# A change to a kernel

A Trainium2 kernel in Tile. Each change is traced through the code before it is run; then its result is given, and at the end why.

## The inputs

From the reference program:

~~~python
D_MODEL = 1024
BATCH = 1
SEQ = 512
DEPTH = 2
CHUNK = 64
N_A = DEPTH // 2
N_B = DEPTH - N_A
HGRN_EXPAND = 128
HGRN_HEADS = D_MODEL // 128
HGRN_FDIM = HGRN_HEADS * HGRN_EXPAND
HGRN_VDIM = D_MODEL // HGRN_HEADS
DIFF_HEADS = D_MODEL // 128
DIFF_HEAD_DIM = D_MODEL // DIFF_HEADS // 2
Q_BLOCK = 128
REL_BUCKETS = 32
REL_MAX_DIST = 128
D_FF = 4 * D_MODEL
EPS = 1e-6
NEG_INF = -1e30
kernel_name = "yoco_hgrn2_diffattn_trunk"
_drawn_inputs = setup_inputs
def setup_inputs(seed: int = 0) -> dict:
    key = jax.random.key(seed)
    ks = jax.random.split(key, 24)
    D = D_MODEL
    def w(k, shape, fan_in):
        return jax.random.normal(k, shape, jnp.float32) * fan_in ** -0.5
    def gain(k, shape):
        return 1.0 + 0.05 * jax.random.normal(k, shape, jnp.float32)
    return {
        "x": jax.random.normal(ks[0], (BATCH, SEQ, D), jnp.float32),
        "a_norm_pre": gain(ks[1], (N_A, D)),
        "a_norm_post": gain(ks[2], (N_A, D)),
        "a_w_in": w(ks[3], (N_A, D, 2 * HGRN_FDIM + 2 * D), D),
        "a_lb": 0.1 * jax.random.normal(ks[4], (N_A, HGRN_FDIM), jnp.float32),
        "a_gate_norm": gain(ks[5], (N_A, HGRN_VDIM)),
        "a_w_out": w(ks[6], (N_A, D, D), D),
        "kv_norm": gain(ks[7], (D,)),
        "w_kv": w(ks[8], (D, 2 * D), D),
        "b_norm_pre": gain(ks[9], (N_B, D)),
        "b_norm_post": gain(ks[10], (N_B, D)),
        "b_w_q": w(ks[11], (N_B, D, D), D),
        "b_lambda": 0.1 * jax.random.normal(ks[12], (N_B, 4, DIFF_HEAD_DIM), jnp.float32),
        "b_subln": gain(ks[13], (N_B, 2 * DIFF_HEAD_DIM)),
        "b_w_out": w(ks[14], (N_B, D, D), D),
        "rel_bias": 0.2 * jax.random.normal(ks[15], (REL_BUCKETS, 2 * DIFF_HEADS), jnp.float32),
        "mlp_norm_pre": gain(ks[16], (DEPTH, D)),
        "mlp_norm_post": gain(ks[17], (DEPTH, D)),
        "mlp_w_up": w(ks[18], (DEPTH, D, D_FF), D),
        "mlp_w_down": w(ks[19], (DEPTH, D_FF, D), D_FF),
    }
def setup_inputs(seed=0):
    import zlib
    import numpy as np
    out = dict(_drawn_inputs(seed))
    spreads = {}
    factors = {'b_norm_pre': 4.135}
    for name, (base, spread) in spreads.items():
        noise = np.random.default_rng([zlib.crc32(name.encode()), seed]).standard_normal(out[name].shape)
        drawn = base * np.exp(spread * noise) if base else spread * noise
        out[name] = __import__('jax').numpy.asarray(drawn.astype(out[name].dtype))
    for name, factor in factors.items():
        out[name] = (out[name] * factor).astype(out[name].dtype)
    return out
~~~

## The kernel

This version passes the check below. Parts that the changes do not touch are left out, as marked.

~~~python
import math
from contextlib import ExitStack, nullcontext
from itertools import chain
import concourse.bass as bass
import concourse.tile as tile
from concourse import mybir
from concourse._compat import with_exitstack
F32 = mybir.dt.float32
F32R = mybir.dt.float32r
I32 = mybir.dt.int32
U8 = mybir.dt.uint8
AF = mybir.ActivationFunctionType
ALU = mybir.AluOpType
AX = mybir.AxisListType
P = 128
D = 1024
S = 512
NH = 8
EPS = 1e-6
LAM_INIT = 0.8 - 0.6 * math.exp(-0.3 * 1)
LEVELS = (1, 2, 4, 8, 16, 32)
NB = 640
NREP = 32
CHAIN_AHEAD = 300
W_XSUM, W_XRSTD = 14.5, 6.3
W_POST, W_POST_LAST = 4.0, 3.4
W_NEW, W_NEWSUM, W_RSTD = 5.8, 9.7, 4.5
W_GATE_FIRST, W_GATE, W_LEVEL = 10.0, 5.7, 2.15
W_KEYS, W_STATE = 1.5, 0.8
W_HEAD, W_HEAD_LAST, W_STORE = 11.7, 9.0, 5.5
W_QK, W_NEXT, W_P, W_PER_TILE, W_PT = 3.6, 0.94, 5.0, 0.66, 2.5
G_APRE, G_APOST, G_KV, G_BPRE, G_BPOST = 0, 8, 16, 24, 32
G_MPRE, G_MPOST = (40, 48), (56, 64)
G_LB, G_GATE, G_SUB = 72, 80, 81
G_N = 82
class Plan:
    def __init__(self, tc):
        self.tc, self.t, self.chains, self.done = tc, 0.0, [], set()
    def spawn(self, gen, delay=0.0):
        self.chains.append([self.t + delay, None, gen])
    def until(self, *keys):
        return lambda: all(k in self.done for k in keys)
    def _step(self, c):
        try:
            r = next(c[2])
        except StopIteration:
            return False
        c[0], c[1] = (self.t, r) if callable(r) else (self.t + (r or 0.0), None)
        return True
    def run(self, main):
        m = [0.0, None, main]
        while m or self.chains:
            for c in self.chains:
                if c[0] <= self.t and (c[1] is None or c[1]()):
                    with self.tc.high_priority(offset=CHAIN_AHEAD):
                        if not self._step(c):
                            self.chains.remove(c)
                    break
            else:
                if m and m[0] <= self.t and (m[1] is None or m[1]()):
                    if not self._step(m):
                        m = None
# ... lines 63 to 68 left out
def trunk_kernel(ctx: ExitStack, tc: tile.TileContext, x_t, w_qf, w_g, w_gs, w_i, w_is, w_ao, w_kv, w_q, w_bo, w_up, w_us, w_dn,
                 gains, lam_p, rel, onehot, ident_d, mask_d, out_t):
    nc = tc.nc
    PSUM = bass.MemoryType.PSUM
    cp = ctx.enter_context(tc.tile_pool(name="cp", bufs=1))
    wp = ctx.enter_context(tc.tile_pool(name="wp", bufs=1))
    pm = ctx.enter_context(tc.tile_pool(name="pm", bufs=1, space=PSUM))
    dr = ctx.enter_context(tc.tile_pool(name="dr", bufs=1, space=bass.MemoryType.DRAM))
    def mmt(name):
        return pm.tile([P, 512], F32, tag="mm", name=name, bufs=4)
    def smt(name):
        return pm.tile([P, 512], F32, tag="sm", name=name, bufs=4)
    v, a, g = nc.vector, nc.scalar, nc.gpsimd
    plan = Plan(tc)
    done, until, spawn = plan.done.add, plan.until, plan.spawn
    class pe:
        @staticmethod
        def matmul(out, lhsT, rhs, **kw):
            n, m = rhs.free_size(), lhsT.free_size()
            load = 0.107 * m / P
            plan.t += 0.0025 + (max(n / 2400, load) if lhsT.dtype == F32R else max(4 * n / 2400, 2 * load))
            nc.tensor.matmul(out, lhsT, rhs, **kw)
        @staticmethod
        def transpose(out, in_, identity):
            plan.t += 0.109
            nc.tensor.transpose(out, in_, identity)
    xhi = [cp.tile([P, 2, S], F32R, name=f"xhi{i}") for i in range(4)]
    xlo = [cp.tile([P, 2, S], F32R, name=f"xlo{i}") for i in range(4)]
    xraw = [cp.tile([P, 2, S], F32, tag=f"uhi{i}", name=f"xraw{i}", bufs=1) for i in range(4)]
    uhi = [cp.tile([P, 2, S], F32R, tag=f"uhi{i}", name=f"uhi{i}", bufs=1) for i in range(4)]
    sums = [cp.tile([P, 4, 256], F32, tag=f"ulo{i}", name=f"sums{i}", bufs=1) for i in (1, 2)]
    ulo = [cp.tile([P, 2, S], F32R, tag=f"ulo{i}", name=f"ulo{i}", bufs=1) for i in range(4)]
    res = [x_t.rearrange("(k p) t -> p k t", p=P)[:, :, lo:hi] for lo, hi in ((0, 256), (256, 512))]
    gn = cp.tile([P, G_N], F32, name="gn")
    a.dma_start(gn, gains)
    ident = cp.tile([P, P], F32, name="ident")
    mask = cp.tile([P, len(LEVELS), 64], U8, name="mask")
    onesd = cp.tile([P, P], F32, name="onesd")
    v.memset(onesd, 1.0 / D)
    ones1 = cp.tile([P, P], F32, name="ones1")
    v.memset(ones1, 1.0)
    lb = cp.tile([P, NH], F32, name="lb")
    oml = cp.tile([P, NH], F32, name="oml")
    rb = cp.tile([P, S], F32, name="rb")
    rcol = cp.tile([P, 4], F32, name="rcol")
    nrcol = cp.tile([P, 4], F32, name="nrcol")
    ea = rb
    gnh = cp.tile([P, G_N], F32, name="gnh")
    v.tensor_scalar(gnh, gn, -0.5, None, op0=ALU.mult)
    epsc = cp.tile([P, 1], F32, name="epsc")
    v.memset(epsc, EPS)
    eps15 = cp.tile([P, 1], F32, name="eps15")
    v.memset(eps15, EPS ** 1.5)
    nlam = cp.tile([P, 1], F32, name="nlam")
    subg = cp.tile([P, 1], F32, name="subg")
    bias_dr = dr.tile([16, NREP, NB], F32, name="bias_dr")
    def fetch_w(src, ncols, pr, name, pieces=1):
        per = 1024 // ncols
        raw = wp.tile([P, per, ncols], F32, tag="raw", name=f"raw_{name}_{pr}", bufs=4)
        n = per // pieces
        for i in range(pieces):
            nc.sync.dma_start(raw[:, i * n:(i + 1) * n, :], src[:, per * pr + i * n:per * pr + (i + 1) * n, :])
        return raw
    last_split, marks = [], {}
    def split_w(raw, gain, pr, name):
        per, ncols = raw.shape[1:]
        hi = wp.tile([P, per, ncols], F32R, tag="whi", name=f"whi_{name}_{pr}", bufs=8)
        lo = wp.tile([P, per, ncols], F32R, tag="wlo", name=f"wlo_{name}_{pr}", bufs=8)
        if gain is None:
            last_split[:] = [a.activation(hi, raw, AF.Copy)]
            v.tensor_tensor(lo, raw, hi.bitcast(F32), op=ALU.subtract)
        elif gain.shape[1] == 1:
            a.activation(hi, raw, AF.Copy, scale=gain)
            v.scalar_tensor_tensor(lo, raw, gain, hi.bitcast(F32), op0=ALU.mult, op1=ALU.subtract)
# ... lines 143 to 149 left out
    def split_d(raw, src, name):
        n, ncols = raw.shape[1:]
        hi = wp.tile([P, n, ncols], F32R, tag="whi", name=f"whi_{name}", bufs=8)
        lo = wp.tile([P, n, ncols], F32R, tag="wlo", name=f"wlo_{name}", bufs=8)
        a.activation(lo, raw, AF.Copy, scale=-1.0)
        a.activation(hi, raw, AF.Copy)
        g.dma_start(lo, src.bitcast(F32R), accum_op=ALU.add)
        return [(hi[:, j, :], lo[:, j, :]) for j in range(n)]
    def split_b(raw, name):
        n, ncols = raw.shape[1:]
        hi = wp.tile([P, n, ncols], F32R, tag="whi", name=f"whi_{name}", bufs=8)
        lo = wp.tile([P, n, ncols], F32R, tag="wlo", name=f"wlo_{name}", bufs=8)
        a.activation(hi, raw, AF.Copy)
        v.tensor_tensor(lo, raw, hi.bitcast(F32), op=ALU.subtract)
        return [(hi[:, i, :], lo[:, i, :]) for i in range(n)]
    def split_halves(src, name, aside):
        if not aside:
            return load_w(src, 256, None, name)
        out = []
        for pr in range(2):
            out += split_d(fetch_w(src, 256, pr, name), src[:, 4 * pr:4 * pr + 4, :], f"{name}_{pr}")
        return out
    def xpart(j, n):
        lo, hi = halves[n]
        return [(xhi[r][:, j, lo:hi], xlo[r][:, j, lo:hi]) for r in range(4)]
    def load_w(src, ncols, gain, name):
        out = []
        for pr in range(ncols // 128):
            out += split_w(fetch_w(src, ncols, pr, name), gain, pr, name)
        return out
    def mm3(ps, lh, ll, rh, rl, start, stop, sk=False):
        pe.matmul(ps, lh, rh, start=start, stop=False, skip_group_check=sk)
        pe.matmul(ps, lh, rl, start=False, stop=False, skip_group_check=sk)
        pe.matmul(ps, ll, rh, start=False, stop=stop, skip_group_check=sk)
    def wmm(ps, wt, kt, c0, xh, xl, lo, hi, start, stop, sk=False):
        wh, wl = wt[kt]
        j = kt % 2
        mm3(ps, wh[:, c0:c0 + P], wl[:, c0:c0 + P], xh[kt // 2][:, j, lo:hi], xl[kt // 2][:, j, lo:hi], start, stop, sk)
    def xmm(ps, wt, kt, ncols, t0, start, stop):
        wh, wl = wt[kt]
        j = kt % 2
        mm3(ps, xhi[kt // 2][:, j, t0:t0 + P], xlo[kt // 2][:, j, t0:t0 + P], wh[:, :ncols], wl[:, :ncols], start, stop)
    def rsqrt_col(ms, add, out, scale=1.0, aside=False):
        n = ms.shape[1]
        x = cp.tile([P, 4], F32, tag="nx", name="nx", bufs=4)[:, :n]
        t = cp.tile([P, 4], F32, tag="nt", name="nt", bufs=4)[:, :n]
        if isinstance(add, float):
            v.tensor_scalar(x, ms, scale, add, op0=ALU.mult, op1=ALU.add)
        else:
# ... lines 199 to 210 left out
    def mean_cols(parts, n, ones):
        ps = smt("ps_mc")[:, :n // P]
        for t in range(n // P):
            for i, sq in enumerate(parts):
                pe.matmul(ps[:, t:t + 1], sq[:, t * P:(t + 1) * P], ones[:, 0:1], start=(i == 0), stop=(i == len(parts) - 1))
        return ps
    def col(name):
        return cp.tile([P, 4], F32, tag="ny", name=name, bufs=6)
    halves = ((0, 256), (256, 512))
    def mean_rows(parts, n, first=1.0):
        ps = smt("ps_mr")[:, :n]
        if first != 1.0:
            a.activation(parts[0], parts[0], AF.Copy, scale=first)
        for i, sq in enumerate(parts):
            pe.matmul(ps, onesd, sq, start=(i == 0), stop=(i == len(parts) - 1))
        return ps
    def rsqrt_rows(tmp, ms, add):
        n = ms.shape[1]
        y, t = tmp
        if add is None:
            a.activation(y, ms, AF.Ln, bias=epsc)
        elif isinstance(add, float):
            x = ms
            a.activation(y, x, AF.Ln)
        else:
            x = add
            v.tensor_tensor(x, ms, add, op=ALU.add)
            a.activation(y, x, AF.Ln)
        a.activation(y, y, AF.Exp, scale=-0.5)
        if add is None:
            v.scalar_tensor_tensor(t, ms, EPS, y, op0=ALU.add, op1=ALU.mult)
        else:
            v.tensor_tensor(t, x, y, op=ALU.mult)
        v.tensor_tensor(t, t, y, op=ALU.mult)
        v.scalar_tensor_tensor(y, t, -3.0, y, op0=ALU.add, op1=ALU.mult)
        return y
    def bounds(pool, ps_list, zacc, h, gpost, eab, want, name, gpre=None):
        lo, hi = halves[h]
        n = hi - lo
        xhs = [xhi[pr][:, :, lo:hi] for pr in range(4)]
        xls = [xlo[pr][:, :, lo:hi] for pr in range(4)]
        rst = pool.tile([P, 8, n], F32, tag="big", name=f"rs_{name}{h}", bufs=3)
        tmp = pool.tile([P, 4, 2, n], F32, tag="big", name=f"ss_{name}{h}", bufs=3)
        rs = [rst[:, 2 * pr:2 * pr + 2, :] for pr in range(4)]
        for pr in range(4):
            g.dma_start(rs[pr], res[h][:, 2 * pr:2 * pr + 2, :])
        if want != "out":
            res[h] = dr.tile([P, 8, n], F32, name=f"res_{name}{h}")
        def sums(src, nm, last=None):
            acc = tmp[:, 0]
            for pr in range(4):
                sq = acc if pr == 0 else tmp[:, 1 + pr % 2]
                if pr == 3 and last:
                    for j in range(2):
                        a.activation(sq[:, j, :], src(pr, j), AF.Square)
                        last(pr, j)
                        if j == 0:
                            v.tensor_tensor(acc[:, 0, :], acc[:, 0, :], sq[:, 0, :], op=ALU.add)
# ... lines 269 to 279 left out
        def ps_of(pr, j):
            return ps_list[4] if h == 1 and pr == 3 and j == 1 else ps_list[pr][:, j]
        zs = [zacc[:, 2 * pr:2 * pr + 2, lo:hi] for pr in range(4)]
        if gpre is None:
            def src(pr, j):
                v.tensor_tensor(zs[pr][:, j], ps_of(pr, j), zs[pr][:, j], op=ALU.add)
                return zs[pr][:, j]
        else:
            def src(pr, j):
                a.activation(zs[pr][:, j], ps_of(pr, j), AF.Copy)
                return zs[pr][:, j]
        def early(pr, j):
            kt = gpost + 2 * pr + j
            if want == "out":
                a.activation(zs[pr][:, j, :], zs[pr][:, j, :], AF.Copy, scale=gnh[:, kt:kt + 1])
        parts = sums(src, "p", early if h == 1 else None)
        yield W_POST if h == 0 else W_POST_LAST
        tmps = tmp[:, 3, 0], tmp[:, 3, 1]
        if h == 1 and want == "out":
            s = rsqrt_rows(tmps, mean_rows([eab[:, lo:hi]] + parts, n, D / P), 0.0)
        else:
            s = rsqrt_rows(tmps, mean_rows(parts, n), None if eab is None else eab[:, lo:hi])
        def new(pr, _):
            t = zs[pr]
            if h == 1 and want == "out":
                v.tensor_tensor(t, t, s.unsqueeze(1).to_broadcast([P, 2, n]), op=ALU.mult)
            else:
                for j in range(2):
                    kt = gpost + 2 * pr + j
                    v.scalar_tensor_tensor(t[:, j, :], t[:, j, :], gnh[:, kt:kt + 1], s, op0=ALU.mult, op1=ALU.mult)
            r = rs[pr]
            v.tensor_tensor(r, t, r, op=ALU.add)
            if want == "out":
                nc.sync.dma_start(out_t.rearrange("(k p) t -> p k t", p=P)[:, 2 * pr:2 * pr + 2, lo:hi], r)
                return
# ... lines 315 to 321 left out
            return r
        if want == "out":
            for pr in range(4):
                new(pr, None)
            done(("out", h))
            return
        parts = sums(new, "n")
        yield W_NEW
        done(("x", name, h))
        yield W_NEWSUM
        ms = mean_rows(parts, n)
        if want == "ea":
            a.activation(ea[:, lo:hi], ms, AF.Square, scale=math.sqrt(EPS), bias=eps15)
        else:
            s = rsqrt_rows((tmp[:, 3, 0], tmp[:, 3, 1]), ms, None)
            a.activation(rb[:, lo:hi], s, AF.Copy, scale=-0.5)
            yield W_RSTD
            pc = smt("ps_rc")
            for i in range(n // P):
                pe.matmul(pc[:, i:i + 1], rb[0:1, lo + i * P:lo + (i + 1) * P], ones1[0:1, 0:1], start=True, stop=True)
            v.tensor_copy(rcol[:, lo // P:hi // P], pc[:, :n // P])
        done(("r", name, h))
    def by_halves(wt, xh, xl, name, before_last=()):
        for h, (lo, hi) in enumerate(halves):
            banks = [mmt(f"{name}_h{h}_{i}") for i in range(4)]
            views = [b.rearrange("p (j t) -> p j t", j=2) for b in banks]
            if h == 1:
                views.append(smt(f"{name}_last")[:, 0:256])
            if h == 0:
                for kt in range(8):
                    if kt in dict(before_last):
                        yield dict(before_last)[kt]
                    for n in range(8):
                        wmm(views[n // 2][:, n % 2, :], wt[n // 4], kt, (n % 4) * P, xh, xl, lo, hi,
                            kt == 0 and n % 2 == 0, kt == 7, True)
                        yield 0
            else:
                for n in range(8):
                    ps = views[4] if n == 7 else views[n // 2][:, n % 2, :]
                    for kt in range(8):
                        wmm(ps, wt[n // 4], kt, (n % 4) * P, xh, xl, lo, hi, kt == 0, kt == 7)
                        yield 0
            yield views
    def load_both(srcs, gain, name, after=None):
        wt = [[], []]
        for pr in range(4):
            with tc.issue_after(after.ins) if after is not None and pr >= 2 else nullcontext():
                for i in range(2):
                    wt[i] += split_w(fetch_w(srcs[i], 512, pr, f"{name}{i}"), gain, pr, f"{name}{i}")
        return wt
    def out_proj(wsrc, gain, name, before_last):
        wt = load_both(wsrc, gain, name)
        return by_halves(wt, uhi, ulo, name, before_last)
    def block(pool, proj, gpost, name, layer, want):
        gpre = gn[:, G_MPRE[layer]:G_MPRE[layer] + 8]
        zacc = pool.tile([P, 8, S], F32, name=f"zacc{layer}")
        pool.tile([P, 48], F32, name=f"room{layer}")
        last_u = []
        h = 0
        for r in proj:
            if isinstance(r, list):
                spawn(bounds(pool, r, zacc, h, gpost, None, "ea", name, gpre), 0.3)
                h += 1
            else:
                yield r
        def split_u(ps, pr, lo, hi, n):
            r = pool.tile([P, 2, S], F32, tag="r", name=n, bufs=2)[:, :, 0:hi - lo]
            a.activation(r, ps, AF.Relu)
            keep_u(r, pr, lo, hi)
        def keep_u(r, pr, lo, hi):
            a.activation(r, r, AF.Square)
            last_u[:] = [a.activation(uhi[pr][:, :, lo:hi], r, AF.Copy)]
            v.tensor_tensor(ulo[pr][:, :, lo:hi], r, uhi[pr][:, :, lo:hi].bitcast(F32), op=ALU.subtract)
        zb = zacc.rearrange("p (r j) t -> p r j t", j=2)
        b11, b12, b21, b22 = [zb[:, :, j, lo:hi] for j in range(2) for lo, hi in halves]
        def sums_x():
            parts = []
            for n, (out, in0, in1) in enumerate(((b11, b11, b12), (b12, b22, b12), (b22, b11, b22), (b21, b22, b21))):
# ... lines 400 to 403 left out
                if n < 3:
                    t = pool.tile([P, 2, 4, 256], F32R, tag="big", name=f"t{layer}_{n}", bufs=3)
# ... lines 406 to 415 left out
        class Pair:
            def __init__(self, q, p, ts):
                self.p, self.nm, ws = p, f"{layer}_{q}_{p}", w_us[layer, q - 1]
                self.t1, self.t3, self.t2, self.t4 = ts
                def raw(n):
                    return wp.tile([P, 2, 512], F32, tag="raw", name=f"raw_{n}{self.nm}", bufs=4)
# ... lines 422 to 438 left out
                self.r = pool.tile([P, 2, S], F32, tag="r", name=f"r{self.nm}", bufs=2)
            def prod(self, ps, w, b, first):
                for k in range(4):
                    mm3(ps, w[0][:, k * P:(k + 1) * P], w[1][:, k * P:(k + 1) * P], *b[k], first and k == 0, k == 3, True)
                    yield 0
            def keep(self, ps, name):
                t = pool.tile([P, 256], F32, tag="ev", name=f"{name}{self.nm}", bufs=4)
                a.activation(t, ps, AF.Copy)
                return t
            def begin(self):
                yield from self.prod(self.x, self.a11, xpart(0, 0), True)
                self.p1 = self.keep(self.x, "p1")
                yield from self.prod(self.z, self.s1, self.t1, True)
                self.p5 = self.keep(self.z, "p5")
            def go_on(self, alone):
                yield from self.prod(self.x, self.s2, self.t2, False)
                u2 = self.keep(self.x, "u2")
                yield from self.prod(self.y, self.a12, xpart(1, 0), True)
                v.tensor_tensor(self.r[:, 0, 0:256], self.y, self.p1, op=ALU.add)
                if alone:
                    yield from self.seventh()
                yield from self.prod(self.z, self.s4, xpart(1, 1), False)
                v.tensor_tensor(self.r[:, 0, 256:512], self.z, u2, op=ALU.add)
                a.activation(self.r[:, 0, :], self.r[:, 0, :], AF.Relu)
                if not alone:
                    yield from self.seventh()
            def seventh(self):
                c22 = self.r[:, 1, 256:512]
                yield from self.prod(self.x, self.s3, self.t3, False)
                v.tensor_tensor(c22, self.x, self.p5, op=ALU.add)
                a.activation(c22, c22, AF.Relu, scale=-1.0)
            def end(self):
                yield from self.prod(self.x, self.a22, self.t4, False)
                a.activation(self.r[:, 1, 0:256], self.x, AF.Relu, scale=-1.0)
                keep_u(self.r, self.p, 0, S)
        def up_pairs(q, ts):
            one = Pair(q, 0, ts)
            yield from one.begin()
            for p in range(1, 5):
                yield from one.go_on(p == 4)
                if p < 4:
                    other = Pair(q, p, ts)
                    yield from other.begin()
                yield from one.end()
                one = other
        for q in range(4):
            if q == 0:
                wt = [load_w(w_up[layer, i], 512, None, f"up{layer}_{i}") for i in range(2)]
                for h, (lo, hi) in enumerate(halves):
                    yield until(("x", name, h))
                    for pr in range(4):
                        ps = mmt(f"up{layer}_{h}_{pr}").rearrange("p (j t) -> p j t", j=2)
                        for j in range(2):
                            n = 2 * pr + j
                            for kt in range(8):
                                wmm(ps[:, j, :], wt[n // 4], kt, (n % 4) * P, xhi, xlo, lo, hi, kt == 0, kt == 7)
                                yield 0
                        split_u(ps, pr, lo, hi, f"r{layer}_{h}_{pr}")
                ts = sums_x()
            else:
                yield from up_pairs(q, ts)
            if q < 3:
                for i in range(2):
                    wt = load_w(w_dn[layer, q, i], 512, None, f"dn{layer}_{q}_{i}")
                    pss = [mmt(f"dn{layer}_{q}_{i}_{n4}") for n4 in range(4)]
# ... lines 504 to 507 left out
                    for kt, n4 in order:
                        wmm(pss[n4], wt, kt, n4 * P, uhi, ulo, 0, S, kt == 0, kt == 7)
                        if kt == 7:
                            n = 4 * i + n4
# ... lines 512 to 517 left out
            else:
                wt = load_both(w_dn[layer, q], None, f"dn{layer}_{q}_", last_u[0])
                h = 0
                for r in by_halves(wt, uhi, ulo, f"dn{layer}"):
                    if isinstance(r, list):
                        spawn(bounds(pool, r, zacc, h, G_MPOST[layer], ea, want, f"m{layer}"), 0.3)
                        h += 1
                    else:
                        yield r
    def head_norm(pool, po, add, name, last):
        os = pool.tile([P, 4, P], F32, tag="os", name=f"os_{name}", bufs=2)
# ... lines 529 to 540 left out
        for c in range(4):
            pe.transpose(pt[:, c * P:(c + 1) * P], os[:, c, :], ident)
        yield pt
    def store_u(h, src):
        oh = uhi[h // 2][:, h % 2, :]
        a.activation(oh, src, AF.Copy)
        v.tensor_tensor(ulo[h // 2][:, h % 2, :], src, oh.bitcast(F32), op=ALU.subtract)
    def first_loads(hp):
        gain = gn[:, G_APRE:G_APRE + 8]
        xv = x_t.rearrange("(k p) t -> p k t", p=P)
        xs = [xraw[kt // 2][:, kt % 2, :] for kt in range(8)]
        ws = [wp.tile([P, 4, 256], F32, tag="raw", name=f"raw_qf0_{i}", bufs=4) for i in range(2)]
        parts = [[wp.tile([P, 4, 256], F32R, tag=t, name=f"{t}_qf0_{i}", bufs=8) for t in ("whi", "wlo")] for i in range(2)]
        w0 = [(parts[kt // 4][0][:, kt % 4, :], parts[kt // 4][1][:, kt % 4, :]) for kt in range(8)]
        def split_w0(k0, k1):
            i, lo = divmod(k0, 4)
            sl = slice(lo, lo + k1 - k0)
            a.activation(parts[i][0][:, sl, :], ws[i][:, sl, :], AF.Copy)
            v.tensor_tensor(parts[i][1][:, sl, :], ws[i][:, sl, :], parts[i][0][:, sl, :].bitcast(F32), op=ALU.subtract)
        def fetch_w0(k0):
            i, lo = divmod(k0, 4)
            nc.sync.dma_start(ws[i][:, lo:lo + 2, :], w_qf[0][:, k0:k0 + 2, :])
# ... lines 563 to 565 left out
        for pr in (1, 2, 3):
            fetch_w0(2 * pr)
            nc.sync.dma_start(xraw[pr], xv[:, 2 * pr:2 * pr + 2, :])
        nc.sync.dma_start(ident, ident_d)
        maskf = hp.tile([P, len(LEVELS), 64], F32, tag="os", name="maskf", bufs=2)
        nc.sync.dma_start(maskf, mask_d)
        for kt in range(8):
            if kt > 0 and kt % 2 == 0:
                split_w0(kt, kt + 2)
            xh, xl = xhi[kt // 2][:, kt % 2], xlo[kt // 2][:, kt % 2]
            a.activation(xh, xs[kt], AF.Copy, scale=gain[:, kt:kt + 1])
            v.scalar_tensor_tensor(xl, xs[kt], gain[:, kt:kt + 1], xh.bitcast(F32), op0=ALU.mult, op1=ALU.subtract)
# ... lines 578 to 580 left out
    def squares(hp, xs):
        sq = [hp.tile([P, 2, S], F32, tag="vt", name=f"sqx{pr}", bufs=3) for pr in range(4)]
        with tc.issue_after(last_split[0].ins):
            for pr in range(4):
                a.activation(sq[pr], xraw[pr], AF.Square)
        for pr in range(1, 4):
            v.tensor_tensor(sq[0], sq[0], sq[pr], op=ALU.add)
        return sq[0]
    def block_sums(xs, ts):
        gain = gn[:, G_APRE:G_APRE + 8]
        e, f = sums
        def copies(r):
            for n, t in enumerate((e, f)):
                a.activation(t[:, r], xs[2 * r][:, n * 256:n * 256 + 256], AF.Copy, scale=gain[:, 2 * r:2 * r + 1])
        def split(src, sign, n):
            if n < 3:
                hi, lo = [wp.tile([P, 4, 256], F32R, tag=t, name=f"{t}_x{n}", bufs=8) for t in ("whi", "wlo")]
            else:
                hi, lo = [u[3].rearrange("p j (r t) -> p (j r) t", r=2) for u in (uhi, ulo)]
            a.activation(hi, src, AF.Copy, scale=sign)
            if sign > 0:
                v.tensor_tensor(lo, src, hi.bitcast(F32), op=ALU.subtract)
            else:
                v.scalar_tensor_tensor(lo, src, -1.0, hi.bitcast(F32), op0=ALU.mult, op1=ALU.subtract)
            ts.append([(hi[:, r, :], lo[:, r, :]) for r in range(4)])
        def odd(n, out, op):
            for r in range(4):
                v.scalar_tensor_tensor(out[:, r], xs[2 * r + 1][:, n * 256:n * 256 + 256], gain[:, 2 * r + 1:2 * r + 2],
                                       out[:, r], op0=ALU.mult, op1=op)
# ... lines 610 to 623 left out
    def start(hp, xs, maskf):
        lbe = cp.tile([P, NH], F32, name="lbe")
        lbz = cp.tile([P, NH], F32, name="lbz")
        alb = gn[:, G_LB:G_LB + NH]
        v.tensor_tensor(lbe, alb, alb, op=ALU.subtract)
        a.activation(lbe, lbe, AF.Exp)
        v.reciprocal(lbz, lbe)
        v.tensor_tensor(lbe, lbe, lbz, op=ALU.mult)
        v.tensor_tensor(lb, lbe, lbe, op=ALU.subtract)
        v.tensor_scalar(oml, lb, -1.0, 1.0, op0=ALU.mult, op1=ALU.add)
        v.tensor_copy(mask, maskf)
        yield until("w1")
        ssum = squares(hp, xs)
        yield W_XSUM
        rsqrt_col(mean_cols([ssum[:, j, :] for j in range(2)], S, onesd), EPS, rcol, aside=True)
        v.tensor_scalar(nrcol, rcol, -1.0, None, op0=ALU.mult)
        done("rcol")
        dg = hp.tile([P, 4, P], F32, tag="os", name="dg", bufs=2)
        v.tensor_tensor(dg, ident.unsqueeze(1).to_broadcast([P, 4, P]), rcol.unsqueeze(2).to_broadcast([P, 4, P]), op=ALU.mult)
        yield W_XRSTD
        ps = smt("ps_sp")
        pe.matmul(ps, ones1, dg.rearrange("p c t -> p (c t)"), start=True, stop=True)
        v.tensor_copy(rb, ps)
        done("rb")
    def params(hp):
        lp = hp.tile([1, 256], F32, name="lp")
        a.dma_start(lp, lam_p)
        lpv = lp.rearrange("p (a b d) -> p a b d", a=2, b=2)
        pr_ = lpv[:, :, 0, :]
        v.tensor_tensor(pr_, pr_, lpv[:, :, 1, :], op=ALU.mult)
        l2 = hp.tile([1, 2], F32, name="l2")
        v.tensor_reduce(l2, pr_, axis=AX.X, op=ALU.add)
        a.activation(l2, l2, AF.Exp)
        l1 = hp.tile([1, 1], F32, name="l1")
        v.tensor_tensor(l1, l2[:, 0:1], l2[:, 1:2], op=ALU.subtract)
        v.tensor_scalar(l1, l1, LAM_INIT, -1.0, op0=ALU.add, op1=ALU.mult)
        yield 15.0
        psl = smt("psl")
        pe.matmul(psl[:, 0:1], ones1[0:1, :], l1, start=True, stop=True)
        v.tensor_copy(nlam, psl[:, 0:1])
        v.tensor_scalar(subg, gn[:, G_SUB:G_SUB + 1], 1.0 - LAM_INIT, None, op0=ALU.mult)
        relt = hp.tile([32, 16], F32, name="relt")
        a.dma_start(relt, rel)
        tb = hp.tile([P, NB], F32, name="tb")
        oht, bw = tb[0:32], tb[64:80]
        a.dma_start(oht, onehot)
        for c0, c1 in ((0, 512), (512, NB)):
            psb = smt(f"psb{c0}")
            pe.matmul(psb[:16, :c1 - c0], relt, oht[:, c0:c1], start=True, stop=True)
            v.tensor_copy(bw[:, c0:c1], psb[:16, :c1 - c0])
        nc.gpsimd.dma_start(bias_dr, bw.unsqueeze(1).to_broadcast([16, NREP, NB]))
        done("par")
    def hgrn(hp, w0, xs):
        def gate(ps, tag, name):
            z = hp.tile([P, S], F32, tag=tag, name=f"{tag}_{name}", bufs=4 if tag == "g" else 2)
            e = hp.tile([P, S], F32, tag="ek" if tag == "k" else "e", name=f"e{tag}_{name}", bufs=2 if tag == "k" else 1)
            v.tensor_tensor(z, ps, rb, op=ALU.mult)
            a.activation(e, z, AF.Sigmoid)
            return z, e
        def head(h, pss):
            if h < 2:
                yield until("rb")
            kk, tf = gate(pss[1], "k", h)
            a.activation(kk, kk, AF.Sigmoid, scale=-1.0)
            v.tensor_scalar(tf, tf, oml[:, h:h + 1], lb[:, h:h + 1], op0=ALU.mult, op1=ALU.add)
            qq, sg = gate(pss[0], "q", h)
            qc = hp.tile([P, 4, 192], F32, tag="qc", name=f"qc{h}", bufs=2)
            v.scalar_tensor_tensor(qc[:, :, 0:P], qq.rearrange("p (c t) -> p c t", c=4), oml[:, h:h + 1],
                                   sg.rearrange("p (c t) -> p c t", c=4), op0=ALU.mult, op1=ALU.mult)
            v.tensor_tensor(qq.rearrange("p (c t) -> p c t", c=4), qc[:, :, 0:P],
                            tf.rearrange("p (c t) -> p c t", c=4), op=ALU.mult)
            odd = a.activation(qc[:, :, P:192], qq.rearrange("p (c b two) -> p c b two", c=4, two=2)[:, :, :, 1], AF.Copy)
            if h == 1:
                marks["a"] = odd
                spawn(block_sums(xs, ts), W_GATE_FIRST)
            yield W_GATE if h >= 2 else W_GATE_FIRST
            if h >= 2:
                yield until(("mix", h - 2))
            sc = hp.tile([P, 896], F32, tag="sc", name=f"sc{h}", bufs=2)
            scd = sc[:, 0:512].rearrange("p (c t) -> p c t", c=4)
            def between(li, s, to, ps):
                m, n = to.shape[0], to.shape[1]
                v.copy_predicated(to.rearrange("p c (b two s) -> p c b two s", two=2, s=s)[:, :, :, 1, :],
                                  mask[:m, li, :].rearrange("p (b s) -> p b s", s=s).unsqueeze(1)
                                  .to_broadcast([m, n, P // (2 * s), s]),
                                  ps.rearrange("p c (b s) -> p c b s", s=s))
            g0 = [smt(f"g0_{h}_{c2}")[:, 0:384].rearrange("p (c t) -> p c t", c=2) for c2 in range(2)]
            for c in range(4):
                pe.matmul(g0[c // 2][:, c % 2, :], kk[:, c * P:(c + 1) * P], qc[:, c, :], start=True, stop=True)
                if c % 2 == 1:
                    yield 0
            tt_ = hp.tile([P, S], F32, tag="tt", name=f"tt{h}", bufs=2)
            tcur = tf
            toff = 0
            for li, s in enumerate(LEVELS + (64,)):
                nb = S // (2 * s)
                qv = qq.rearrange("p (b two s) -> p b two s", two=2, s=s)
# ... lines 721 to 723 left out
                if 1 < s <= 64:
                    for c in range(4):
                        pe.matmul(ps[:m, c * 64:(c + 1) * 64], kk[:, c * P:c * P + m], qv[:, c * b:(c + 1) * b, 1, :],
                                  start=True, stop=True)
                tv = tcur.rearrange("p (b two) -> p b two", two=2)
                v.tensor_tensor(qv[:, :, 1, :], qv[:, :, 1, :], tv[:, :, 0:1].to_broadcast([P, nb, s]), op=ALU.mult)
# ... lines 730 to 744 left out
            for c in range(3):
                pe.transpose(pt[:, c * P:(c + 1) * P], kk[:, c * P:(c + 1) * P], ident)
            a.activation(sc[:, 512:896], pt[:, 0:384], AF.Copy)
            done(("rec", h))
# ... lines 749 to 753 left out
            for c in range(3):
                pe.matmul(ps[:, c * P:(c + 1) * P], sc[:, 512 + c * P:512 + (c + 1) * P], vt[:, c, hc:hc + P],
                          start=True, stop=True)
            st = hp.tile([P, 3, P], F32, tag="st", name=f"st{h}", bufs=2)
            a.activation(st[:, 0, :], ps[:, 0:P], AF.Copy)
# ... lines 759 to 763 left out
            for c in range(4):
                pe.matmul(po[:, c * P:(c + 1) * P], sc[:, c * P:(c + 1) * P], vt[:, c, hc:hc + P], start=True, stop=c == 0)
                if c > 0:
                    pe.matmul(po[:, c * P:(c + 1) * P], qq[:, c * P:(c + 1) * P], st[:, c - 1, :], start=False, stop=True)
                yield 0
            done(("po", h))
            for pt in head_norm(hp, po, EPS, f"a{h}", h == NH - 1):
                if isinstance(pt, float):
                    yield pt
            v.tensor_tensor(gg, pt, gg, op=ALU.mult)
            store_u(h, gg)
            yield W_STORE
            done(("mix", h))
        vts, ggs, ts = {}, {}, []
        def banks(name):
            return [mmt(f"{name}_{n}") for n in "xyz"]
        def gate_weights(p):
            src, nm = w_gs[p - 1], f"gs{p}"
            ra, rs = [wp.tile([P, 2, 512], F32, tag="raw", name=f"raw_{n}{nm}", bufs=4) for n in "as"]
# ... lines 783 to 793 left out
        def gates_pair(p, ws):
# ... lines 795 to 797 left out
            g0, g1 = ggs[2 * p], ggs[2 * p + 1] = [hp.tile([P, S], F32, tag="g", name=f"g_{2 * p + j}", bufs=4) for j in range(2)]
            lo, hi = slice(0, 256), slice(256, 512)
            t1, t3, t2, t4 = ts
            def prod(ps, w, b, first):
                for k in range(4):
                    mm3(ps, w[0][:, k * P:(k + 1) * P], w[1][:, k * P:(k + 1) * P], *b[k], first and k == 0, k == 3, True)
                    yield 0
            def swish(gg, sign):
                if sign > 0:
                    v.tensor_tensor(gg, gg, rb, op=ALU.mult)
                else:
                    v.scalar_tensor_tensor(gg, gg, -1.0, rb, op0=ALU.mult, op1=ALU.mult)
                e = hp.tile([P, S], F32, tag="e", name=f"e{nm}{sign}", bufs=1)
                a.activation(e, gg, AF.Sigmoid)
                v.tensor_tensor(gg, gg, e, op=ALU.mult)
            yield from prod(x, a11, xpart(0, 0), True)
            a.activation(g0[:, lo], x, AF.Copy)
            yield from prod(z, s1, t1, True)
            a.activation(g1[:, hi], z, AF.Copy)
            yield from prod(y, a12, xpart(1, 0), True)
            v.tensor_tensor(g0[:, lo], y, g0[:, lo], op=ALU.add)
            yield from prod(x, s2, t2, False)
# ... lines 820 to 825 left out
            a.activation(g1[:, lo], x, AF.Copy)
            yield from prod(y, a22, t4, True)
            v.tensor_tensor(g1[:, lo], y, g1[:, lo], op=ALU.add)
            swish(g1, -1)
        def values_pairs():
            nm = "is"
            def raw(n):
                return wp.tile([P, 1, 1024], F32, tag="raw", name=f"raw_{n}{nm}", bufs=4)
            def block(n, i):
                r = raw(n)
                nc.sync.dma_start(r, w_is[:, i:i + 1, :])
                return r
# ... lines 838 to 852 left out
            v0, v1 = vts[2], vts[3] = [hp.tile([P, 4, 256], F32, tag="vt", name=f"vt{p}", bufs=3) for p in (2, 3)]
            t1, t3, t2, t4 = ts
            def prod(ps, w, b, first):
                for m in range(2):
                    for k in range(4):
                        f = slice(k * 256, k * 256 + 256)
                        mm3(ps[:, m, :], *[t[:, m * P:(m + 1) * P] for t in b[k]], w[0][:, f], w[1][:, f],
                            first and m == 0 and k == 0, k == 3, True)
                        yield 0
            def keep(out, ps, n, r):
                for m in range(2):
                    tt = 2 * n + m
                    a.activation(out[:, tt, :], ps[:, m, :], AF.Copy, scale=r[:, tt:tt + 1])
            def more(out, ps, n, r):
                for m in range(2):
                    tt = 2 * n + m
                    v.scalar_tensor_tensor(out[:, tt, :], ps[:, m, :], r[:, tt:tt + 1], out[:, tt, :], op0=ALU.mult, op1=ALU.add)
            yield from prod(x, a11, xpart(0, 0), True)
            keep(v0, x, 0, rcol)
            yield from prod(z, s1, t1, True)
            keep(v1, z, 1, nrcol)
            yield from prod(y, a12, xpart(1, 0), True)
            more(v0, y, 0, rcol)
            yield from prod(x, s2, t2, False)
            keep(v0, x, 1, rcol)
            yield from prod(z, s4, xpart(1, 1), False)
            more(v0, z, 1, rcol)
            yield from prod(x, s3, t3, False)
            more(v1, x, 1, nrcol)
# ... lines 882 to 884 left out
        for p in range(4):
# ... lines 886 to 903 left out
            if p == 0:
# ... lines 905 to 907 left out
                vts[0], vts[1] = [hp.tile([P, 4, 256], F32, tag="vt", name=f"vt{i}", bufs=3) for i in range(2)]
# ... lines 909 to 935 left out
    def values(ps, wv, t2):
        for j in range(2):
            for kt in range(8):
                xmm(ps[:, j, :], wv, kt, 256, (2 * t2 + j) * P, kt == 0, kt == 7)
                yield 0
    def keep_values(vt, ps, t2):
        for j in range(2):
            tt = 2 * t2 + j
            a.activation(vt[:, tt, :], ps[:, j, :], AF.Copy, scale=rcol[:, tt:tt + 1])
    def load_qkv(hq):
        wq = load_w(w_q[hq], 256, gn[:, G_BPRE:G_BPRE + 8], f"wq{hq}")
        wkv = load_w(w_kv[hq], 512, gn[:, G_KV:G_KV + 8], f"wkv{hq}")
        return wq, [tuple(w[:, 0:256] for w in kt) for kt in wkv], [tuple(w[:, 256:512] for w in kt) for kt in wkv]
# ... lines 949 to 952 left out
        for t2, (lo, hi) in enumerate(halves):
# ... lines 954 to 961 left out
    def attention(ap, f):
        top, low = slice(0, 64), slice(64, P)
        def slots(h):
            i = (0, 1, 2, 0, 1, 2, 1, 2)[h]
            if i == 2:
                return [ap.tile([P, S], F32R, tag=f"kq{n}", name=f"kq{n}_{h}", bufs=1) for n in range(5)]
            u = [t[2 + i][:, j, :] for t in (uhi, ulo) for j in range(2)]
            return u + [ap.tile([P, S], F32R, tag=f"kq5{i}", name=f"kq5_{h}", bufs=1)]
        def keep_k(ks, ps):
            t = ap.tile([P, S], F32, tag="kf", name="kf", bufs=2)
            v.tensor_tensor(t, ps, rb, op=ALU.mult)
            for k, own, other in ((ks[0], top, low), (ks[1], low, top)):
                a.activation(k[own], t[own], AF.Copy)
                v.tensor_tensor(k[other], t[own], k[own].bitcast(F32), op=ALU.subtract)
        def keep_q(qs, ql, ps):
            t = ap.tile([P, S], F32, tag="kf", name="qf", bufs=2)
            v.scalar_tensor_tensor(t, ps, 0.125, rb, op0=ALU.mult, op1=ALU.mult)
            for q, own, other in ((qs[0], top, low), (qs[1], low, top)):
                a.activation(q[own], t[own], AF.Copy)
                v.tensor_tensor(ql[own], t[own], q[own].bitcast(F32), op=ALU.subtract)
                a.activation(q[other], t[own], AF.Copy)
        def unit(h, qi, kq, vt, bt, po, mx):
# ... lines 984 to 998 left out
            for m, ps in enumerate(pss):
                l = ap.tile([P, nk], F32, tag=f"lg{m}_{qi}", name=f"l{h}_{qi}_{m}", bufs=1)
# ... lines 1001 to 1014 left out
            at = ap.tile([P, S], F32, tag="at", name=f"at{h}_{qi}", bufs=2)
# ... lines 1016 to 1031 left out
        def attend(h, kq, vt):
            bt = ap.tile([P, 2, S], F32, tag="bt", name=f"bt{h}", bufs=2)
            for r in range(0, P, NREP):
                src = bass.AP(bias_dr.tensor, bias_dr.offset + 2 * h * NREP * NB + 127 - r,
                              [[NB - 1, NREP], [NREP * NB, 2], [1, S]])
                nc.sync.dma_start(bt[r:r + NREP], src)
            g.memset(bt[0:64, :, 448:512], -1e30)
            po = smt(f"ao{h}")
            mx = ap.tile([P, 4, 8], F32, tag="mx", name=f"mx{h}", bufs=2)
            for qi in range(4):
                spawn(unit(h, qi, kq, vt, bt, po, mx), W_QK)
        for hq in range(4):
            vt = ap.tile([P, 4, 256], F32, tag="vt", name=f"av{hq}", bufs=2)
# ... lines 1045 to 1071 left out
    def main():
        with tc.tile_pool(name="hg", bufs=1) as hp:
# ... lines 1074 to 1086 left out
        with tc.tile_pool(name="mlp0", bufs=1, reuse_waits="tile") as mp:
# ... lines 1088 to 1093 left out
        with tc.tile_pool(name="at", bufs=1, reuse_waits="tile") as ap:
# ... lines 1095 to 1100 left out
        with tc.tile_pool(name="mlp1", bufs=1, reuse_waits="tile") as mp:
# ... lines 1102 to 1105 left out
def _bucket_onehot(np):
    half, exact, far = 16, 8, 128
    relpos = np.arange(NB) - 511
    n = np.abs(relpos)
    nf = np.maximum(n, 1).astype(np.float32)
    large = exact + (np.log(nf / np.float32(exact)) / np.float32(math.log(far / exact)) * np.float32(half - exact)).astype(np.int32)
    b = np.where(relpos > 0, half, 0) + np.where(n < exact, n, np.minimum(large, half - 1))
    oh = np.zeros((32, NB), np.float32)
    oh[b, np.arange(NB)] = 1.0
    return oh
# ... lines 1116 to 1118 left out
    def blocks(w, ncols):
        k, n = w.shape
        return np.ascontiguousarray(w.reshape(k // P, P, n // ncols, ncols).transpose(2, 1, 0, 3))
    def block_pairs(w, ncols):
        w = w.reshape(4, 2, P, -1, 2, ncols // 2).transpose(3, 2, 4, 1, 0, 5)
        w = np.stack([w[:, :, i, j] for i, j in ((0, 0), (1, 1), (0, 1), (1, 0))], axis=2)
        return np.ascontiguousarray(w.reshape(-1, P, 4, 2 * ncols))
    def quads(w):
        return block_pairs(w, 256).reshape(3, 4, P, 4, 512)
# ... lines 1128 to 1132 left out
    mask = np.zeros((P, len(LEVELS), 64), np.float32)
# ... lines 1134 to 1162 left out
def kernel(**inputs):
# ... lines 1164 to 1170 left out
    args = [nc.dram_tensor(n, w.shape, _mybir.dt.from_np(w.dtype), kind="ExternalInput").ap() for n, w in arrays.items()]
    args.append(nc.dram_tensor("out_0_dram", (D, S), _mybir.dt.float32, kind="ExternalOutput").ap())
# ... lines 1173 to 1177 left out
~~~

## The check

Each version is built for the chip and then run in the instruction-level simulator with its race detector on. The run must end, and the outputs must be finite and agree with the reference within bounds. A version can fail by a data race, a semaphore race, a deadlock, NaN or inf, wrong values, a read of memory that it has not written, or a refusal by the build. The simulator fills memory that was never written with NaN and refuses most reads of bytes that still belong to an earlier tile. Tile gives a tile its slot at its first write; tiles of one tag take their slots in the order in which the code first writes them, while other ready work may be reordered; a deadlock over slots is found when the kernel is built. The race detector takes semaphore waits and drains, with what follows from them, as order. Queue order serves between TensorE's matmuls and transposes, except in the row-tile case below; on another engine it does not order a compute instruction's write after an earlier compute instruction's read, whatever the distance. It also counts as data races, when nothing orders them, two engines on one PSUM bank and 32-partition quadrant, reads included; two matmuls from different row tiles of one tiling mode into one bank and quadrant; and two Pool instructions in which different Q7 cores both read or both write the same 16 partitions, the cores being counted from each operand's start partition. A wait on an engine's compute instruction covers its earlier compute instructions. Most reads of SBUF or PSUM bytes last written under another tensor's name are refused, padding included.

## Change 1, to the kernel above

~~~diff
--- before.py
+++ after.py
@@ -92,28 +92,42 @@
         def transpose(out, in_, identity):
             plan.t += 0.109
             nc.tensor.transpose(out, in_, identity)
-    xhi = [cp.tile([P, 2, S], F32R, name=f"xhi{i}") for i in range(4)]
-    xlo = [cp.tile([P, 2, S], F32R, name=f"xlo{i}") for i in range(4)]
-    xraw = [cp.tile([P, 2, S], F32, tag=f"uhi{i}", name=f"xraw{i}", bufs=1) for i in range(4)]
-    uhi = [cp.tile([P, 2, S], F32R, tag=f"uhi{i}", name=f"uhi{i}", bufs=1) for i in range(4)]
-    sums = [cp.tile([P, 4, 256], F32, tag=f"ulo{i}", name=f"sums{i}", bufs=1) for i in (1, 2)]
-    ulo = [cp.tile([P, 2, S], F32R, tag=f"ulo{i}", name=f"ulo{i}", bufs=1) for i in range(4)]
+    FAR, NEAR, BETWEEN = 0, 64, 128
+    cp.tile([P, 16], F32, name="room")
+    xh_t = cp.tile([P, 8 * S + 32], F32R, name="xhi")
+    gn = cp.tile([P, 96], F32, name="gn")[:, :G_N]
+    xl_t = cp.tile([P, 8 * S + 32], F32R, name="xlo")
+    gnh = cp.tile([P, 96], F32, name="gnh")[:, :G_N]
+    xr_t = cp.tile([P, 8 * S + 32], F32, tag="uhi", name="xraw", bufs=1)
+    uh_t = cp.tile([P, 8 * S + 32], F32R, tag="uhi", name="uhi", bufs=1)
+    mask = cp.tile([P, len(LEVELS), 64], U8, name="mask")
+    sm_t = cp.tile([P, 6 * S + 32], F32, tag="ulo", name="sums", bufs=1)
+    ul_t = cp.tile([P, 6 * S + 32], F32R, tag="ulo", name="ulo", bufs=1)
+    lb = cp.tile([P, NH], F32, name="lb")
+    oml = cp.tile([P, NH], F32, name="oml")
+    rcol = cp.tile([P, 4], F32, name="rcol")
+    nrcol = cp.tile([P, 4], F32, name="nrcol")
+    ul3_t = cp.tile([P, 2 * S + 32], F32R, name="ulo3")
+    xhi, xlo, uhi, ulo = [], [], [], []
+    def put(pairs, at):
+        for views, *ts in pairs:
+            views[:] = []
+            for t in ts:
+                n = t.shape[1] // (2 * S)
+                t = t[:, at // 4:at // 4 + 2 * n * S].rearrange("p (r j t) -> p r j t", j=2, t=S)
+                views.extend(t[:, r] for r in range(n))
+    x_at, u_at = ((xhi, xh_t), (xlo, xl_t)), ((uhi, uh_t), (ulo, ul_t, ul3_t))
+    put(x_at, NEAR)
+    put(u_at, FAR)
+    xraw = [xr_t[:, 2 * i * S:2 * (i + 1) * S].rearrange("p (j t) -> p j t", j=2) for i in range(4)]
+    sums = [sm_t[:, 2 * i * S:2 * (i + 1) * S].rearrange("p (r t) -> p r t", r=4) for i in (1, 2)]
     res = [x_t.rearrange("(k p) t -> p k t", p=P)[:, :, lo:hi] for lo, hi in ((0, 256), (256, 512))]
-    gn = cp.tile([P, G_N], F32, name="gn")
     a.dma_start(gn, gains)
     ident = cp.tile([P, P], F32, name="ident")
-    mask = cp.tile([P, len(LEVELS), 64], U8, name="mask")
     onesd = cp.tile([P, P], F32, name="onesd")
     v.memset(onesd, 1.0 / D)
-    ones1 = cp.tile([P, P], F32, name="ones1")
-    v.memset(ones1, 1.0)
-    lb = cp.tile([P, NH], F32, name="lb")
-    oml = cp.tile([P, NH], F32, name="oml")
     rb = cp.tile([P, S], F32, name="rb")
-    rcol = cp.tile([P, 4], F32, name="rcol")
-    nrcol = cp.tile([P, 4], F32, name="nrcol")
     ea = rb
-    gnh = cp.tile([P, G_N], F32, name="gnh")
     v.tensor_scalar(gnh, gn, -0.5, None, op0=ALU.mult)
     epsc = cp.tile([P, 1], F32, name="epsc")
     v.memset(epsc, EPS)
@@ -247,6 +261,8 @@
     def bounds(pool, ps_list, zacc, h, gpost, eab, want, name, gpre=None):
         lo, hi = halves[h]
         n = hi - lo
+        if h == 0 and want != "out":
+            put(x_at, FAR if want == "ea" else BETWEEN)
         xhs = [xhi[pr][:, :, lo:hi] for pr in range(4)]
         xls = [xlo[pr][:, :, lo:hi] for pr in range(4)]
         rst = pool.tile([P, 8, n], F32, tag="big", name=f"rs_{name}{h}", bufs=3)
@@ -338,8 +354,8 @@
             yield W_RSTD
             pc = smt("ps_rc")
             for i in range(n // P):
-                pe.matmul(pc[:, i:i + 1], rb[0:1, lo + i * P:lo + (i + 1) * P], ones1[0:1, 0:1], start=True, stop=True)
-            v.tensor_copy(rcol[:, lo // P:hi // P], pc[:, :n // P])
+                pe.matmul(pc[:, i:i + 1], rb[0:1, lo + i * P:lo + (i + 1) * P], onesd[0:1, 0:1], start=True, stop=True)
+            v.tensor_scalar(rcol[:, lo // P:hi // P], pc[:, :n // P], float(D), None, op0=ALU.mult)
         done(("r", name, h))
     def by_halves(wt, xh, xl, name, before_last=()):
         for h, (lo, hi) in enumerate(halves):
@@ -482,6 +498,7 @@
                 yield from one.end()
                 one = other
         for q in range(4):
+            put(u_at, NEAR if q < 3 else FAR)
             if q == 0:
                 wt = [load_w(w_up[layer, i], 512, None, f"up{layer}_{i}") for i in range(2)]
                 for h, (lo, hi) in enumerate(halves):
@@ -642,8 +659,8 @@
         v.tensor_tensor(dg, ident.unsqueeze(1).to_broadcast([P, 4, P]), rcol.unsqueeze(2).to_broadcast([P, 4, P]), op=ALU.mult)
         yield W_XRSTD
         ps = smt("ps_sp")
-        pe.matmul(ps, ones1, dg.rearrange("p c t -> p (c t)"), start=True, stop=True)
-        v.tensor_copy(rb, ps)
+        pe.matmul(ps, onesd, dg.rearrange("p c t -> p (c t)"), start=True, stop=True)
+        v.tensor_scalar(rb, ps, float(D), None, op0=ALU.mult)
         done("rb")
     def params(hp):
         lp = hp.tile([1, 256], F32, name="lp")
@@ -659,8 +676,8 @@
         v.tensor_scalar(l1, l1, LAM_INIT, -1.0, op0=ALU.add, op1=ALU.mult)
         yield 15.0
         psl = smt("psl")
-        pe.matmul(psl[:, 0:1], ones1[0:1, :], l1, start=True, stop=True)
-        v.tensor_copy(nlam, psl[:, 0:1])
+        pe.matmul(psl[:, 0:1], onesd[0:1, :], l1, start=True, stop=True)
+        v.tensor_scalar(nlam, psl[:, 0:1], float(D), None, op0=ALU.mult)
         v.tensor_scalar(subg, gn[:, G_SUB:G_SUB + 1], 1.0 - LAM_INIT, None, op0=ALU.mult)
         relt = hp.tile([32, 16], F32, name="relt")
         a.dma_start(relt, rel)
~~~

### Trace

1. The diff in order.
   - Twelve of the x/u tiles and two `sums` tiles become big tiles: `xh_t`, `xl_t`, `xr_t`/`uh_t` (tag "uhi"), `sm_t`/`ul_t` (tag "ulo"), and `ul3_t`. An unused `room` tile is added, `gn` and `gnh` are widened to 96 columns and sliced, and the small tiles move.
   - `put` fills the lists `xhi, xlo, uhi, ulo` with views at byte offset 0, 64 or 128.
   - `ones1` goes.
   - `bounds` calls `put(x_at, ...)` at h == 0.
   - The `rcol`, `rb` and `nlam` broadcasts use `onesd` and multiply by `float(D)`.
   - `block` calls `put(u_at, ...)` at each q.

2. View arithmetic. `n = t.shape[1] // (2 * S)`: for `xh_t` 4128 // 1024 = 4, for `ul_t` 3104 // 1024 = 3, for `ul3_t` 1056 // 1024 = 1. The `ulo` list therefore has 3 + 1 = 4 entries. The largest offset is 128 // 4 = 32 elements, and 32 + 4096 = 4128 is exactly the end of `xh_t`. For u the largest is 16: 16 + 3072 = 3088 of 3104, and 16 + 1024 = 1040 of 1056. `t[:, r]` is [P, 2, S], as before. Nothing leaves a tile.

3. `sums`: i = 1 gives columns 1024:2048 and i = 2 gives 2048:3072, inside 3104, and four rows of 256 fill each. `xraw[i]` covers 1024 i to 1024 (i + 1), at most 4096. In `block_sums`, `u[3].rearrange("p j (r t) -> p (j r) t", r=2)` has strides 512 for j and 256 for r, so the axes merge in a view too.

4. Does a stale view survive a `put`? `views[:] = []` changes the list in place, so closures and `by_halves(wt, uhi, ulo, ...)` see new views at their next index. The passing form indexed at trace time, so each use takes the offset then in force. The remaining question is whether data written at one offset is read after a move.

5. x, first move. `first_loads` writes x at NEAR, and the HGRN projections read NEAR. The "ea" bounds is spawned by `block` when `by_halves` yields its first list; that projection reads `uhi`/`ulo`, not x. `put(x_at, FAR)` runs at its h == 0, then `xhs`/`xls` are taken. The h == 1 bounds takes the same FAR views. The up projection waits on `until(("x", name, h))` and reads FAR, and `xpart` in `Pair` reads FAR. Writer and reader agree.

6. x, second move. The last mlp0 bounds, with `want` neither "ea" nor "out", is spawned inside `by_halves` of q == 3. `yield from up_pairs(q, ts)` for q = 3 has ended, so no further FAR read of x is traced. It writes BETWEEN for both halves, and attention reads BETWEEN. The attention block then moves to FAR again, after its q/k/v reads, since `out_proj` consumes u. The mlp1 bounds has want "out" and does not move. The residual comes from `res` in DRAM, not from x.

7. Does a shifted overwrite race with old readers? The FAR h = 0 write of row 0 covers columns 0:256; old NEAR data there was at 16 onward. It is the same named tile, so access history gives overlap dependencies by bytes, and there is no other tensor's name in `xh_t`.

8. u moves. `block` first exhausts `proj`, which reads FAR u. Then q = 0 puts NEAR: `split_u` writes both halves NEAR and the down product for q = 0 reads NEAR over 0:S. q = 1 and q = 2 repeat this at NEAR. q = 3 puts FAR after down q = 2 is traced; `keep_u` writes FAR, and `by_halves` reads FAR. Attention `slots` and `store_u` then use FAR. No u data crosses a move, and no printed chain uses u during the q loop.

9. Shared slot "uhi". `uh_t` can be written only when all of `xr_t` is released, where there were four separate tags. The first writer may be `block_sums` (split n = 3, `uhi[3]`) or `store_u(0)`. `odd` reads `xs[2 * r + 1]` for all r, and formerly `uhi[3]` already had to follow the reads of `xraw[3]`. `copies` and `odd` run over all four r into `e` and `f`, so `xraw[0..2]` is naturally finished too. The exact sequence is in left-out lines 610 to 623.

10. Shared slot "ulo". Formerly `ulo0` had no partner and `ulo[1]` was first written by `store_u(2)`. Now `store_u(0)` writes `ul_t` and needs `sm_t` to be finished. Split n = 3 writes `ulo[3]` while its source is in `sm_t`; `ul3_t` is untagged and separate, so that circular wait does not arise. Is `store_u(0)` traced after `block_sums`? `block_sums` is spawned by head 1 with delay `W_GATE_FIRST` = 10. Head 0 yields 10, then about seven levels of 2.15 (15), then state, then a head norm weighted 11.7, so `store_u(0)` comes roughly 25 or more plan units after `block_sums` begins. Its yields are left out, so the margin is likely but not exact.

11. Arithmetic of `onesd`. 1/1024 is a power of two and `float(D)` is 1024, so scaling down and back is exact. `rb`: the sum over partitions of dg/1024 times 1024. `rcol`: `rb[0:1]` times `onesd[0:1, 0:1]`, then 1024. `nlam` likewise. VectorE reads one PSUM operand and writes SBUF with immediates, which is legal. `onesd` is written by memset at the start. All three printed uses of `ones1` are changed; left-out lines cannot be checked for another.

12. Space. Growth is 64 (room) + 5 × 128 + 2 × 56 = 816 bytes, less 512 for `ones1`, so about 304 bytes per partition plus padding. The full total cannot be formed. `room` is never written, like the existing `room{layer}` tile.

13. `gn` and `gnh` as slices: `a.dma_start(gn, gains)` fills 82 columns, and every gain index is below 82. The 14 padding columns are never read. `mask`, `lb`, `oml`, `rcol` and `nrcol` only move in declaration order; their writers are unchanged, except the `rcol` write in `bounds` (step 11).

14. Weighing. No fault follows from the printed lines. The riskiest new access is the `store_u(0)` write to `ulo[0]` in the slot of `sums`; the spawn of `block_sums` in head 1's gate, well ahead of head 0's levels and norm, makes it late enough. A slot deadlock there is the leading residual risk, then lack of space. The forecast is a pass.

Verdict before the run: it passes the check (chance of passing: 77 in 100).

### Result

The version passed the check.

## Why change 1 passed

A near version deadlocked:

~~~text
DeadlockException: Deadlock detected!
Tile ulo_75 (needed by I-726, InstTensorScalarPtr from kernel.py::617) is waiting for a slot of tag 'ulo' (without tag= or offset=, a tile's tag is its name) of pool 'cp' (bufs=1); all of that tag's slots are held by sums_74.
Tile wlo_a11is_1534 (needed by I-1535, InstActivation from kernel.py::164) is waiting for a slot of tag 'wlo' of pool 'wp' (bufs=8); all of that tag's slots are held by wlo_dgs1_1005, wlo_qf4_0_1216, wlo_qf4_1_1223, wlo_qf5_0_1380, wlo_qf5_1_1387, wlo_x0_613, wlo_x1_649, wlo_x2_692.
[cut]
~~~

From that version to this one:

~~~diff
--- before.py
+++ after.py
@@ -102,12 +102,20 @@
     uh_t = cp.tile([P, 8 * S + 32], F32R, tag="uhi", name="uhi", bufs=1)
     mask = cp.tile([P, len(LEVELS), 64], U8, name="mask")
-    sm_t = cp.tile([P, 8 * S + 32], F32, tag="ulo", name="sums", bufs=1)
-    ul_t = cp.tile([P, 8 * S + 32], F32R, tag="ulo", name="ulo", bufs=1)
+    sm_t = cp.tile([P, 6 * S + 32], F32, tag="ulo", name="sums", bufs=1)
+    ul_t = cp.tile([P, 6 * S + 32], F32R, tag="ulo", name="ulo", bufs=1)
+    lb = cp.tile([P, NH], F32, name="lb")
+    oml = cp.tile([P, NH], F32, name="oml")
+    rcol = cp.tile([P, 4], F32, name="rcol")
+    nrcol = cp.tile([P, 4], F32, name="nrcol")
+    ul3_t = cp.tile([P, 2 * S + 32], F32R, name="ulo3")
     xhi, xlo, uhi, ulo = [], [], [], []
     def put(pairs, at):
-        for views, t in pairs:
-            t = t[:, at // 4:at // 4 + 8 * S].rearrange("p (r j t) -> p r j t", j=2, t=S)
-            views[:] = [t[:, r] for r in range(4)]
-    x_at, u_at = ((xhi, xh_t), (xlo, xl_t)), ((uhi, uh_t), (ulo, ul_t))
+        for views, *ts in pairs:
+            views[:] = []
+            for t in ts:
+                n = t.shape[1] // (2 * S)
+                t = t[:, at // 4:at // 4 + 2 * n * S].rearrange("p (r j t) -> p r j t", j=2, t=S)
+                views.extend(t[:, r] for r in range(n))
+    x_at, u_at = ((xhi, xh_t), (xlo, xl_t)), ((uhi, uh_t), (ulo, ul_t, ul3_t))
     put(x_at, NEAR)
     put(u_at, FAR)
@@ -119,9 +127,5 @@
     onesd = cp.tile([P, P], F32, name="onesd")
     v.memset(onesd, 1.0 / D)
-    lb = cp.tile([P, NH], F32, name="lb")
-    oml = cp.tile([P, NH], F32, name="oml")
     rb = cp.tile([P, S], F32, name="rb")
-    rcol = cp.tile([P, 4], F32, name="rcol")
-    nrcol = cp.tile([P, 4], F32, name="nrcol")
     ea = rb
     v.tensor_scalar(gnh, gn, -0.5, None, op0=ALU.mult)
~~~

The tight place is `split` in `block_sums`. For n = 3, `lo` is a view of `ulo[3]`, and `v.scalar_tensor_tensor(lo, src, -1.0, hi.bitcast(F32), ...)` or its `tensor_tensor` twin reads `src`, which lies in `e` or `f`, the views of `sm_t`. `sm_t` holds the only slot of tag "ulo". If `ulo[3]` lay in a tile of that tag, this first write would need the slot of the tile that it reads.

The near version did this: `ul_t` with 8 * S + 32 columns carried all four entries. The message shows it: `ulo_75`, needed by I-726, an InstTensorScalarPtr, waits while all slots are "held by sums_74". The calls of `split` are among the left-out lines; that `src` lies in `sums_74` is read from `e, f = sums` together with the message. That the `wlo` line follows from this block is likely; the message is cut and names no link.

Here `put` takes three entries from `ul_t` and the fourth from `ul3_t`, whose name is its own tag, so `lo` has a slot while `sm_t` lives. The first write to `ul_t` then comes from `store_u(0)`, after the sums are spent. The old code was safe because `ulo3` had its own tag and the sums sat only in `ulo1` and `ulo2`.

The rule comes from the check's description and the message: a tile takes its slot at its first write, and an instruction cannot free the slot of its own source.

On a chip. No chip run of this version is shown, and a pass in the simulator leaves that open.

The trace in hindsight. The forecast was right. Step 10 decided it: `ul3_t` "is untagged and separate, so that circular wait does not arise", exactly the cycle of the near version. Step 1 is false: "Twelve of the x/u tiles" should be twenty, four each of `xhi`, `xlo`, `xraw`, `uhi` and `ulo`. The other recounted numbers hold: 4128, 3088, 1040, and 816 less 512 giving 304 bytes. Steps 6, 9 and 10 rested partly on left-out lines: the attention reads, the sequence in `block_sums`, and the level yields. The pass settles the slot order of `store_u(0)`, the space, and whether another `ones1` use remained. Step 14 ranked `store_u(0)` riskiest, while the near run shows the `ulo[3]` write is the closer edge.

To carry over. When several tiles are merged into one that shares a single-slot tag with another tile, check every first write into the merged tile for a source that lies in the tile still holding the slot. An entry written from that source needs a slot other than the one its source holds.
